# A change to a kernel

A Trainium2 kernel in Tile. Each change is traced through the code before it is run; then its result is given, and at the end why.

## The inputs

From the reference program:

~~~python
D_MODEL = 1024
BATCH = 1
SEQ = 2048
DEPTH = 1
N_Q_HEADS = 16
N_KV_HEADS = 2
HEAD_DIM = 64
Q_GROUP = N_Q_HEADS // N_KV_HEADS
ATTN_WIDTH = N_Q_HEADS * HEAD_DIM
KV_WIDTH = N_KV_HEADS * HEAD_DIM
WINDOW = 128
BLOCK = 128
NEG_INF = -1e30
NUM_BUCKETS = 32
MAX_DISTANCE = 128
POOL_WINDOWS = (2, 4, 8, 16)
N_POOL_GROUPS = 4
POOL_WIDTH = D_MODEL
POOL_GROUP_WIDTH = POOL_WIDTH // N_POOL_GROUPS
DEEPNORM_ALPHA = (2 * DEPTH) ** 0.25
DEEPNORM_BETA = (8 * DEPTH) ** -0.25
LN_EPS = 1e-5
SPLITS = (ATTN_WIDTH, KV_WIDTH, KV_WIDTH, ATTN_WIDTH, POOL_WIDTH, POOL_WIDTH, D_MODEL, D_MODEL)
IN_WIDTH = sum(SPLITS)
kernel_name = "hybrid_swa_sink_pool_deepnorm_adaln"
_drawn_inputs = setup_inputs
def setup_inputs(seed: int = 0) -> dict:
    key = jax.random.key(seed)
    ks = jax.random.split(key, 16)
    f32 = jnp.float32
    n = lambda k, shape: jax.random.normal(k, shape, f32)
    return {
        "x": n(ks[0], (BATCH, SEQ, D_MODEL)),
        "c": n(ks[1], (BATCH, D_MODEL)),
        "rel_bias": 0.5 * n(ks[2], (NUM_BUCKETS, N_Q_HEADS)),
        "w_ada": 0.1 * D_MODEL ** -0.5 * n(ks[3], (DEPTH, D_MODEL, 3 * D_MODEL)),
        "b_ada": 0.01 * n(ks[4], (DEPTH, 3 * D_MODEL)),
        "w_in": D_MODEL ** -0.5 * n(ks[5], (DEPTH, D_MODEL, IN_WIDTH)),
        "sinks": n(ks[6], (DEPTH, N_Q_HEADS)),
        "w_pool_mix": POOL_GROUP_WIDTH ** -0.5 * n(ks[7], (DEPTH, N_POOL_GROUPS, POOL_GROUP_WIDTH, POOL_GROUP_WIDTH)),
        "pool_scale": 1.0 + 0.1 * n(ks[8], (DEPTH, POOL_WIDTH)),
        "w_attn_proj": DEEPNORM_BETA * ATTN_WIDTH ** -0.5 * n(ks[9], (DEPTH, ATTN_WIDTH, D_MODEL)),
        "w_pool_proj": DEEPNORM_BETA * POOL_WIDTH ** -0.5 * n(ks[10], (DEPTH, POOL_WIDTH, D_MODEL)),
        "w_out": DEEPNORM_BETA * D_MODEL ** -0.5 * n(ks[11], (DEPTH, D_MODEL, D_MODEL)),
        "ln_gain": 1.0 + 0.02 * n(ks[12], (DEPTH, D_MODEL)),
        "ln_bias": 0.02 * n(ks[13], (DEPTH, D_MODEL)),
    }
def setup_inputs(seed=0):
    import zlib
    import numpy as np
    out = dict(_drawn_inputs(seed))
    spreads = {}
    factors = {'c': 4.439,
     'rel_bias': 8.0,
     'w_ada': 4.447,
     'b_ada': 8.0,
     'sinks': 8.0,
     'pool_scale': 7.063,
     'w_attn_proj': 3.191,
     'ln_gain': 2.89,
     'ln_bias': 2.747}
    for name, (base, spread) in spreads.items():
        noise = np.random.default_rng([zlib.crc32(name.encode()), seed]).standard_normal(out[name].shape)
        drawn = base * np.exp(spread * noise) if base else spread * noise
        out[name] = __import__('jax').numpy.asarray(drawn.astype(out[name].dtype))
    for name, factor in factors.items():
        out[name] = (out[name] * factor).astype(out[name].dtype)
    return out
~~~

## The kernel

This version passes the check below. Parts that the changes do not touch are left out, as marked.

~~~python
import math
from contextlib import ExitStack
from itertools import cycle
import numpy as np
import concourse.bass as bass
import concourse.tile as tile
from concourse import mybir
from concourse.masks import make_identity
from concourse._compat import with_exitstack
F32 = mybir.dt.float32
F32R = mybir.dt.float32r
AF = mybir.ActivationFunctionType
ALU = mybir.AluOpType
PSUM = bass.MemoryType.PSUM
DRAM = bass.MemoryType.DRAM
P = 128
D = 1024
S = 2048
KT = D // P
CH = 512
NCH = S // CH
NB = CH // P
HEADS = 16
HD = 64
# ... lines 25 to 30 left out
POOL_W = (2, 4, 8, 16)
# ... lines 32 to 70 left out
):
    nc = tc.nc
    pe, act, dve, pool, sp = (Ordered(tc, e) for e in (nc.tensor, nc.scalar, nc.vector, nc.gpsimd, nc.sync))
    dp = ctx.enter_context(tc.tile_pool(name="dp", bufs=1, space=DRAM))
    cp = ctx.enter_context(tc.tile_pool(name="cp", bufs=1))
    ps = ctx.enter_context(tc.tile_pool(name="ps", bufs=1, space=PSUM))
    wp = ctx.enter_context(tc.tile_pool(name="wp", bufs=1))
# ... lines 78 to 80 left out
    sets = {n: set_tile(n) for n in ("B11", "T1", "B21")}
    ident = cp.tile([P, P], F32, name="ident")
    mod = cp.tile([P, 24], F32, name="mod")
# ... lines 84 to 86 left out
    fix = cp.tile([P, 4, 16], F32, name="fix")
    mhalf = cp.tile([P, 1], F32, name="mhalf")
    warm = cp.tile([P, 1], F32, name="warm")
    wmix_d = dp.tile([KT, P, KT, P], F32, name="wmix_d")
    e_d = dp.tile([HEADS, ET], F32, name="e_d")
    e_rep = dp.tile([P, HEADS, ET], F32, name="e_rep")
    gate_d = dp.tile([KT, P], F32, name="gate_d")
    def set_store(name):
        return {n: dp.tile([2, P, 2, CH], F32, name=f"{name}_{n}") for n in set_names}
    u1_d = set_store("u1")
    wo_d = set_store("wo")
    ain_d = [set_store(f"ain{s}") for s in range(2)]
    pin_d = [set_store(f"pin{s}") for s in range(2)]
    gates_d = {n: dp.tile([2, KT, 2, P, CH], F32, name=f"{n}_d") for n in ("ag", "pg", "ma", "mp")}
    q_d = dp.tile([2, KT, 2, 2, P, CH], F32, name="q_d")
# ... lines 102 to 107 stand in the diff
    def cols2(t, n):
        return t[:, n * D : (n + 1) * D]
    def as32(ap):
        return ap.bitcast(F32)
    def low(engine, dst, src, hi):
        engine.tensor_tensor(dst, src, as32(hi), ALU.subtract)
    def mm(*args, **kw):
        pe.matmul(*args, **kw)
    def mm3(acc, whi, wlo, uhi, ulo, start, stop, **kw):
        mm(acc, whi, uhi, start=start, stop=False, **kw)
# ... lines 118 to 134 stand in the diff
        def weights(self):
            return wp.tile([P, 4, CH], F32, tag="W", bufs=2, name="W")
        def last(self, own):
            return (self.t if own else wp).tile([P, CH], F32, tag="A22", bufs=2, name="A22")
        def split(self):
            return wp.tile([P, D], F32R, tag="wset", bufs=4, name="w_set")
        def turn_of(self, ring):
            return next(self.turns[ring]) if ring in self.turns else None
        def spare(self, dt=F32):
            room = self.turn_of("spare")
            if room is not None:
                return room
            return self.t.tile([P, D], dt, tag="spare", bufs=self.bufs["spare"], name="spare")
        def own(self, name="x", dt=F32, tag="x"):
# ... lines 149 to 157 stand in the diff
        a, d = eng
        t = sets[name]
        a.copy(t[:, i, 0, :], src)
        low(d, t[:, i, 1, :], src, t[:, i, 0, :])
    def put(store, name, i, src):
        sp.dma_start(store[name][i // 2, :, i % 2, :], src)
    def sums_to(ph, store, i, load, work):
# ... lines 165 to 167 left out
        def fetch():
            b.extend((ph.spare(), ph.spare()))
            b.reverse()
            for r in (1, 0):
                load(b[r], r)
        def sub(out, a, c):
            return lambda: pool.tensor_tensor(x(*out), x(*a), x(*c), ALU.subtract)
        todo = [(0, fetch), (2, lambda: work(b[0], 0)), (2.5, lambda: work(b[1], 1))]
# ... lines 176 to 181 left out
        for at, name, z in (
            (3.2, "B11", (0, 0)), (3.4, "B21", (1, 0)), (3.5, "B22", (1, 1)),
            (6.5, "T1", (0, 1)), (7.5, "T2", (1, 1)), (8.5, "T4", (1, 0)), (9, "T3", (0, 0)),
        ):
            todo.append((at, lambda name=name, z=z: put(store, name, i, x(*z))))
        return sorted(todo, key=lambda t: t[0])
    class Quad:
        def __init__(self, srcs, consume):
            self.srcs, self.consume = srcs, consume
        def load_w(self, ph, q=nc.sync, a12=True):
# ... lines 192 to 197 left out
        def load_last(self, ph, own, q=nc.sync):
            self.a22 = ph.last(own)
            q.dma_start(self.a22, self.srcs[1][:, CH:])
        def load(self, ph, own, q=nc.sync, a12=True):
# ... lines 202 to 215 left out
        def late(self, e=nc.gpsimd):
            x = self.w
            e.tensor_tensor(x[:, 3, :], x[:, 3, :], x[:, 1, :], ALU.subtract)
        def first(self):
            return self.w[:, 0:2]
        def second(self):
            return self.w[:, 1::2]
        def third(self):
            return self.w[:, 2:4]
    def halves(hi, lo):
        return [(hi[:, x * CH : (x + 1) * CH], lo[:, x * CH : (x + 1) * CH]) for x in range(2)]
    def by_two(t):
        return t.rearrange("p (a c) -> p a c", a=2)
    def pair_split(ph, raw, a=nc.scalar, d=nc.vector):
        hi, lo = ph.split(), ph.split()
        a.copy(by_two(hi), raw)
        low(d, by_two(lo), raw, by_two(hi))
        return halves(hi, lo)
    def half_split(ph, raw, a=nc.scalar, d=nc.vector):
        s = ph.split()
        hi, lo = s[:, 0:CH], s[:, CH:]
# ... lines 237 to 243 stand in the diff
            cols = slice(i * P, (i + 1) * P)
            mm3(
                acc,
                hi[:, cols],
                lo[:, cols],
                t[:, i, 0, :],
                t[:, i, 1, :],
                first and i == 0,
# ... lines 252 to 264 stand in the diff
        st = []
# ... lines 266 to 272 stand in the diff
                q.late()
                product(c, w[1], "T2")
            else:
                nc.vector.tensor_tensor(c, c, copy[0], ALU.add)
                nc.scalar.copy(p5, b)
            tick()
            nc.vector.tensor_tensor(b, c, p5, ALU.add)
            if not copy:
                product(a, w[0], "B21")
            tick()
            q.consume(ph, 0, 0, a)
            st.append((q, b, c, p5))
# ... lines 285 to 312 left out
    now, due = [0], []
    def defer(ticks, f):
        due.append((now[0] + ticks, len(due), f))
    def run_due(every=False):
        while due and (every or any(d[0] <= now[0] for d in due)):
            d = min(due, key=lambda d: d[:2])
            due.remove(d)
            d[2]()
    def ring(ph, groups, opened, hooks, nxt, after):
        pos = [0, 0]
        def tick():
            for f in hooks.get((pos[0], pos[1]), ()):
                f()
            for f in hooks.get((pos[0] - len(groups), pos[1]), ()):
                f()
            pos[1] += 1
            now[0] += 1
            run_due()
        for gi, grp in enumerate(groups):
            pos[:] = [gi, 0]
            own = gi % 2 == 0 and gi + 1 < len(groups)
            back(ph, grp, opened, (groups + [nxt])[gi + 1], own, tick)
            if gi + 1 < len(groups):
                opened = [front(ph, q, tick) for q in groups[gi + 1]]
# ... lines 337 to 363 stand in the diff
            hi, lo = ph.split(), ph.split()
# ... lines 365 to 378 stand in the diff
                z = seq[i + 2]
                defer(1, lambda z=z: z.load_w(ph, sp))
                defer(2, lambda z=z: z.load_last(ph, False, sp))
                defer(5, lambda z=z: z.sum1(pool))
            tick()
            more = i + 1 < len(quads)
# ... lines 385 to 401 stand in the diff
            gi, at = 0, int(start + offset)
            while gi + 1 < len(sizes) and at >= sizes[gi]:
                at -= sizes[gi]
                gi += 1
            assert at < sizes[gi]
            hooks.setdefault((gi, at), []).append(f)
    TURNS = (
        ("B11", 0, 3), ("T1", 1, 5), ("T2", 3, 7), ("B21", 4, 9), ("T3", 7, 11), ("B22", 8, 13), ("T4", 10, 16),
    )
    def turn_sets(store):
        todo = []
        def raw(name, half):
# ... lines 414 to 418 left out
        for name, at, then in TURNS:
# ... lines 420 to 427 left out
    def kv_quad(s):
        def keep_k(ph, t, src):
            hi, lo = ph.c("k_hi", F32R), ph.c("k_lo", F32R)
            nc.scalar.copy(hi, src)
            low(nc.vector, lo, src, hi)
            defer(2, lambda: [sp.dma_start(cols(k_d[s, :, n, :], t), as32(x)) for n, x in enumerate((hi, lo))])
        def turn_v(ph, t, vt):
            vtp = bank(("pt", "pv")[t]).rearrange("p (b a d) -> p b a d", b=NB, a=2)
            for b in range(NB):
                pe.transpose(vtp[:, b].rearrange("p a d -> p (a d)"), vt[:, b * P : (b + 1) * P], ident)
            hi, lo = (ph.c(n, F32R).rearrange("p (b a d) -> p b a d", b=NB, a=2) for n in ("v_hi", "v_lo"))
            nc.scalar.copy(hi, vtp)
            low(nc.vector, lo, vtp, hi)
            to = v_d[s, :, NB * t : NB * (t + 1)]
            defer(2, lambda: [sp.dma_start(to[:, :, :, n * HD : (n + 1) * HD], as32(x)) for n, x in enumerate((hi, lo))])
        def consume(ph, mi, t, src):
            if mi == 0:
                keep_k(ph, t, src)
# ... lines 446 to 452 stand in the diff
            hi, lo = ph.c("q_hi", F32R), ph.c("q_lo", F32R)
            on["act"].activation(hi, src, AF.Copy, scale=-0.125)
            on["dve"].scalar_tensor_tensor(lo, src, -0.125, as32(hi), ALU.mult, ALU.subtract)
            defer(2, lambda: [sp.dma_start(q_d[s, m + mi, t, n], as32(x)) for n, x in enumerate((hi, lo))])
        return Quad((win[TQ + m], win[TQ + m + 1]), consume)
    def gate_quad(s, name, base, m, full):
        def consume(ph, mi, t, src):
            g = ph.c("sig")
            on["act"].activation(g, src, AF.Tanh, scale=0.5)
            if full:
                on["dve"].scalar_tensor_tensor(g, g, 1.0, src, ALU.add, ALU.mult)
            defer(2, lambda: sp.dma_start(gates_d[name][s, m + mi, t], g))
# ... lines 465 to 472 left out
        return ph.t.tile([P, D], F32, tag=f"wide{i}", bufs=1, name=f"wide{i}")
# ... lines 474 to 517 left out
        for at, f in ((1, sums), (2, squares), (3, power), (4, scale), (6, store)):
# ... lines 519 to 521 left out
    def last_norm(row, z):
        st, mv, rs = (carry[:, row - 13, a:b] for a, b in ((0, 12), (12, 14), (14, 15)))
# ... lines 524 to 546 left out
    def bias_rows():
# ... lines 548 to 552 left out
        for b in range(BUCKETS):
# ... lines 554 to 556 left out
            lo_t, hi_t = 255 - int(ds[-1]), 255 - int(ds[0])
            n = hi_t - lo_t + 1
            assert n == len(ds)
            pool.tensor_scalar(
                et[:, lo_t : hi_t + 1], rel[:, b : b + 1].to_broadcast([HEADS, n]), -1.0, None, ALU.mult
            )
# ... lines 563 to 569 stand in the diff
        kvt, qts, bts = {}, {}, {}
        Es, Ls, pts, xs, pvs, outs, ags, kept = {}, {}, {}, {}, {}, {}, {}, {}
        def load_k(kv):
            k = kvt["k"] = tp.tile([P, 2, P + D], F32R, tag="kk", bufs=1, name="kk")
            mine = slice(kv * HD, (kv + 1) * HD)
            for half in range(2):
                at = slice(half * HD, (half + 1) * HD)
                if s:
                    sp.dma_start(as32(k[at, :, 0:P]), k_d[0, mine, :, D - P :])
                sp.dma_start(as32(k[at, :, P:]), k_d[s, mine])
        def load_v(kv):
            v = kvt["v"] = tp.tile([P, 2 * NB + 1, P], F32R, tag="vv", bufs=1, name="vv")
            if s:
                sp.dma_start(as32(v[:, 0]), v_d[0, :, 2 * NB - 1, kv])
            sp.dma_start(as32(v[:, 1:]), v_d[s, :, :, kv])
        def load_q(h):
# ... lines 586 to 599 stand in the diff
            if n < N:
                j = n // U
                Ls[n] = tp.tile([P, 2, 257], F32, tag="L", bufs=3, name="L")
                pool.tensor_copy(Ls[n][:, :, 256], nsink[:, 2 * j : 2 * j + 2])
        def k0_of(n):
            return P if s == 0 and n % U == 0 else 0
        def values(n):
            k0 = k0_of(n)
            pv = pvs[n] = bank("pv")[:, 0 : 2 * P].rearrange("p (h q) -> p h q", h=2)
            pair = xs.pop(n)
            todo = [(hf, x) for hf in range(k0 // P, 2) for x in pair]
            for i, (hf, x) in enumerate(todo):
                mm(pv, kvt["v"][:, n % U + hf, :], x[:, hf], start=i == 0, stop=i == len(todo) - 1)
        def scores(n):
            k0, b, q = k0_of(n), n % U, qts[n // 2]
            lg = bank("lg").rearrange("p (h k) -> p h k", h=2)
            at = n % 2 * P
            for h in range(2):
                for hl in range(2):
                    mm(
                        lg[:, h, k0:],
                        q[:, h, at : at + P],
                        kvt["k"][:, hl, b * P + k0 : (b + 2) * P],
                        start=h == 0 and hl == 0,
                        stop=hl == 1,
                        skip_group_check=True,
                    )
            return lg
        def transposes(n):
            L = Ls.pop(n)
            pt = ps.tile([P, 2, 2, P], F32, tag="pt", bufs=1, name="pt")
            for hf in range(k0_of(n) // P, 2):
                for h in range(2):
                    pe.transpose(pt[:, hf, h, :], L[:, h, hf * P : (hf + 1) * P], ident)
            return pt
        def finish(j, t):
            x, gate = outs[j, t], ags.pop((j, t))
            i, half = j // 2, j % 2
            pool.tensor_tensor(x, x, gate, ALU.mult)
            if (half, t) == (0, 1):
                b11 = outs[j, 0]
                pool.tensor_tensor(x, x, b11, ALU.subtract)
            if (half, t) != (1, 1):
                name = {(0, 0): "B11", (0, 1): "T1", (1, 0): "B21"}[half, t]
                defer(1, lambda: put(ain_d[s], name, i, x))
                return
            b11, t1, b21 = (outs.pop(z) for z in ((j - 1, 0), (j - 1, 1), (j, 0)))
            outs.pop((j, 1))
            pool.tensor_tensor(t1, x, t1, ALU.subtract)
            pool.tensor_tensor(b11, t1, b11, ALU.subtract)
            pool.tensor_tensor(b21, b21, t1, ALU.subtract)
# ... lines 651 to 675 stand in the diff
                nm = tp.tile([P, 2], F32, tag="nm", bufs=3, name="nm")
                sm = tp.tile([P, 2], F32, tag="sm", bufs=3, name="sm")
                for h in range(2):
                    dve.tensor_tensor_reduce(
                        L[:, h, e0:256],
                        lg[:, h, e0:],
                        bts[j][:, h, e0:],
                        1.0,
                        nsink[:, 2 * j + h : 2 * j + h + 1],
                        ALU.add,
# ... lines 686 to 688 left out
                    act.activation(
                        L[:, h, e0:257],
                        L[:, h, e0:257],
                        AF.Exp,
                        bias=nm[:, h : h + 1],
                        scale=-1.0,
# ... lines 695 to 700 stand in the diff
                if bb == 0:
                    outs[jj, tt] = tp.tile([P, CH], F32, tag="st", bufs=5, name="st")
                if bb == 1:
                    ags[jj, tt] = tp.tile([P, CH], F32, tag="ag", bufs=1, name="ag")
                    sp.dma_start(ags[jj, tt], gates_d["ag"][s, jj, tt])
                for h in range(2):
                    dve.tensor_tensor(
# ... lines 708 to 794 stand in the diff
        nc.vector.memset(fix[:, g, :], 1.0)
        for i in range(w - 1):
            nc.vector.memset(fix[:, g, i : i + 1], w / (i + 1.0))
    nc.scalar.activation(warm, mhalf, AF.Exp)
    rooms = {}
    def fold_parts(ph, g):
        m, r, w = [], [], []
        def fetch():
            for half in range(2):
                r.append(ph.spare())
                sp.dma_start(r[-1], wpt[g, half])
        def fetch_mix():
            sp.dma_start(rooms["w"][:, 2 * D :], mix[g])
        def split(half):
            if half == 0:
                m.extend(ph.own(n, F32R) for n in ("mhi", "mlo"))
                raw = rooms["w"][:, 2 * D :]
                act.copy(m[0], raw)
                low(dve, m[1], raw, m[0])
            w[:] = (cols2(rooms["k"], n) for n in range(2))
            act.copy(w[0], r[half])
            low(dve, w[1], r[half], w[0])
        accs = []
        def fold(half):
            mhi, mlo = m
            hi, lo = w
            for i in range(0, 4, 2):
                acc = bank("pt" if i else "pv").rearrange("p (e c) -> p e c", e=2)
                accs.append((4 * half + i, acc))
                for e in range(2):
                    for ct in range(2):
                        a0 = ct * CH + (i + e) * P
                        cols = slice(ct * 256, (ct + 1) * 256)
                        mm3(acc[:, e], hi[:, a0 : a0 + P], lo[:, a0 : a0 + P], mhi[:, cols], mlo[:, cols], ct == 0, ct == 1)
        def keep():
            for k, acc in accs:
                st = ph.c("st").rearrange("p (m e d) -> p m e d", m=2, e=2)
                act.copy(st.rearrange("p m e d -> p e m d"), acc.rearrange("p e (m d) -> p e m d", m=2))
                dst = wmix_d[2 * g : 2 * g + 2, :, k : k + 2, :].rearrange("m p k d -> p m k d")
                pool.dma_start(dst, st)
            accs.clear()
        return (
            (0, fetch),
            (2, fetch_mix),
            (4, lambda: split(0)),
            (5, lambda: fold(0)),
            (6, lambda: (keep(), split(1))),
            (7, lambda: fold(1)),
# ... lines 843 to 849 stand in the diff
            wa.append(ph.turn_of("extra"))
            sp.dma_start(wa[0], wada[m])
        def work():
            dve.tensor_tensor_reduce(
                wa[0], wa[0], cb, 1.0, mod[:, m : m + 1], ALU.mult, ALU.add, mod[:, m : m + 1]
            )
        return (0, fetch), (3, work)
    def chunk_quads(s):
        def gates(name, base, full):
            return {m: gate_quad(s, name, base, m, full) for m in range(0, KT, 2)}
        q = {m: q_quad(s, m) for m in range(0, KT, 2)}
# ... lines 861 to 869 stand in the diff
        sg = ph.t.tile([P, KT], F32, tag="sg", bufs=1, name="sg")
        cb = ph.t.tile([P, D], F32, tag="cb", bufs=1, name="cb")
        big = ph.t.tile([P, 2 * D], F32, tag="big", bufs=1, name="head_big")
        more_big = ph.t.tile([P, 2 * D + CH], F32, tag="big2", bufs=1, name="head_big2")
        small = ph.t.tile([P, 2 * D], F32, tag="small", bufs=1, name="head_small")
        early = [cp.tile([P, 4 * D], F32, tag=f"set_{n}", name=f"head_{n}") for n in ("T4", "T3", "B22")]
        places = [cols2(t, i) for t in early for i in range(4)] + [cols2(t, i) for t in (big, more_big) for i in range(2)]
        ws = [places[2 * k : 2 * k + 2] for k in range(KT)]
        late = [small[:, i * D : (i + 1) * D] for i in range(2)]
        sp.dma_start(ct, ccol)
        sp.dma_start(cb, c.partition_broadcast(P))
        act.dma_start(mod, bada)
# ... lines 882 to 884 left out
        sets["T2"] = set_tile("T2")
        act.activation(sg, ct, AF.Tanh, scale=0.5)
        dve.tensor_scalar(sg, sg, 0.5, 0.5, ALU.mult, ALU.add)
        dve.tensor_tensor(ct, ct, sg, ALU.mult)
        act.activation(late[0], cb, AF.Tanh, scale=0.5)
# ... lines 890 to 893 left out
        xs, ts, sums, starts = {}, {}, {}, []
# ... lines 895 to 937 left out
        def closing(k):
# ... lines 939 to 941 left out
            hi, lo = sets["T1"][:, k, 0, :], sets["T1"][:, k, 1, :]
            scale = mod[:, KT + k : KT + k + 1]
# ... lines 944 to 948 left out
        opened = [[bank(), bank(), None, None] for q in grp]
# ... lines 950 to 959 left out
        def first_pair(x):
            grp[x].sum1(dve)
            starts.append(pair_split(ph, grp[x].first(), act, dve))
            grp[x].mid(dve)
# ... lines 964 to 967 left out
        opening(1)
        difference(1)
        middle(0)
        modulate_x(1)
# ... lines 972 to 978 stand in the diff
            if name == "T2":
                product(c, w[1], name, True, i0, i1)
            else:
                product(a, w[0], name, False, i0, i1)
        for k in range(2, KT):
# ... lines 984 to 988 left out
            if k == 7:
                more(0, "T2", 0, 1)
# ... lines 991 to 1012 left out
        sets["T3"] = set_tile("T3")
# ... lines 1014 to 1018 left out
            sets["T4"] = set_tile("T4")
        def late_parts(name, c):
            return lambda: [parts(name, i, xs[4 + i][c]) for i in range(4)]
        sets["B22"] = set_tile("B22")
# ... lines 1023 to 1025 left out
    def planner(groups):
        hooks = {}
        def at(group, pos, f):
            hooks.setdefault((group, pos), []).append(f)
        return hooks, at
    def after_start(nxt):
        return nxt[0:2]
    turns = {}
    def first_chunk_start(ph, groups, nxt):
        opened, cb, rest = head(ph, groups[0])
# ... lines 1036 to 1038 left out
        ph.turns["spare"] = cycle([None, None] + [cols2(rooms["w"], n) for n in range(2)])
        ph.turns["extra"] = cycle([cols2(rooms["v"], n) for n in range(2)])
        hooks, at = planner(groups)
        for n, f in rest:
            at(0, n, f)
# ... lines 1044 to 1050 stand in the diff
    def second_chunk_start(ph, opened, groups, nxt):
        hooks, at = planner(groups)
        planned(hooks, turns["now"], False)
        cb = ph.t.tile([P, D], F32, tag="cb", bufs=1, name="cb")
        def gate_rows():
            dve.tensor_scalar(mod[:, 16:24], mod[:, 16:24], 0.5, None, ALU.mult)
            act.dma_start(gate_d.rearrange("k p -> p k"), mod[:, 16:24], allow_slow_non_contiguous=True)
            act.dma_start(cb, gate_d.rearrange("k p -> (k p)").partition_broadcast(P))
        at(0, 0, gate_rows)
        def load_wo(x, k):
            for n in range(2):
                sp.dma_start(cols(x, n), wout[k, n])
        for i in range(4):
            ks = (i, 4 + i)
            todo = sums_to(
# ... lines 1066 to 1069 left out
                lambda x, r: dve.tensor_tensor(x, x, cb, ALU.mult),
            )
            steps(hooks, groups, 2 + 4 * i, todo)
        ring(ph, groups, opened, hooks, nxt, False)
    def chunk_end(ph, s, opened, groups, nxt, store):
# ... lines 1075 to 1081 stand in the diff
                todo = sums_to(
                    ph,
                    u1_d,
                    i,
# ... lines 1086 to 1092 stand in the diff
    def pairs(make):
        return [[make(m), make(m + 2)] for m in (0, 4)]
    chunks = [chunk_quads(s) for s in range(2)]
    attn0 = pairs(lambda m: attn_quad(0, m))
    opened = None
# ... lines 1098 to 1118 stand in the diff
            phases.append((pairs(lambda m, s=s: pool_quad(s, m)), pin_d[s]))
        outs = [out_quad(k) for k in range(0, S // P, 2)]
        phases.append(([outs[i : i + 2] for i in range(0, 8, 2)], wo_d))
        for i, (groups, store) in enumerate(phases):
            hooks = {}
            planned(hooks, turns["now"], False)
            nxt = []
            if i + 1 < len(phases):
                turns["now"] = turn_sets(phases[i + 1][1])
                planned(hooks, turns["now"], True)
                nxt = phases[i + 1][0][0]
# ... lines 1130 to 1141 left out
            opened = ring(ph, groups, opened, hooks, nxt, bool(nxt))
        run_due(True)
_INS = ['xt', 'xr', 'c', 'ccol', 'relT', 'wadat', 'wada', 'bada', 'win', 'wpt', 'sinks', 'mix', 'pscale', 'wap', 'wpp', 'wout', 'gain', 'lnb']
_OUT = (S, D)
def kernel(**inputs):
# ... lines 1147 to 1178 left out
    for name in _INS:
        v = np.ascontiguousarray(laid[name])
        arrays[f"in_{name}_dram"] = v
        args.append(nc.dram_tensor(f"in_{name}_dram", v.shape, mybir.dt.from_np(v.dtype), kind="ExternalInput").ap())
    args.append(nc.dram_tensor("out_0_dram", _OUT, F32, kind="ExternalOutput").ap())
# ... lines 1184 to 1187 left out
~~~

## The check

Each version is built for the chip and then run in the instruction-level simulator with its race detector on. The run must end, and the outputs must be finite and agree with the reference within bounds. A version can fail by a data race, a semaphore race, a deadlock, NaN or inf, wrong values, a read of memory that it has not written, or a refusal by the build. The simulator fills memory that was never written with NaN and refuses most reads of bytes that still belong to an earlier tile. Tile gives a tile its slot at its first write; tiles of one tag take their slots in the order in which the code first writes them, while other ready work may be reordered; a deadlock over slots is found when the kernel is built.

## Change 1, to the kernel above

~~~diff
--- before.py
+++ after.py
@@ -102,6 +102,7 @@
     k_d = dp.tile([2, P, 2, D], F32, name="k_d")
     v_d = dp.tile([2, P, 2 * NB, 2, P], F32, name="v_d")
     px_d = dp.tile([KT, P, S], F32, name="px_d")
+    pw_d = dp.tile([KT, P, S], F32, name="pw_d")
     y_d = dp.tile([S // P, P, KT, P], F32, name="y_d")
     def cols(t, n):
         return t[:, n * CH : (n + 1) * CH]
@@ -118,17 +119,24 @@
         mm(acc, whi, ulo, start=False, stop=False, **kw)
         mm(acc, wlo, uhi, start=False, stop=stop, **kw)
     def bank(tag="mm"):
-        return ps.tile([P, CH], F32, tag=tag, bufs=5 if tag == "mm" else 1, name=tag)
+        if tag in ("c1", "pv"):
+            return phase_ps["now"].tile([P, CH], F32, tag=tag, bufs=phase_ps["pv"] if tag == "pv" else 1, name=tag)
+        return ps.tile([P, CH], F32, tag=tag, bufs=4 if tag == "mm" else 1, name=tag)
+    phase_ps = {}
     on = {"act": nc.scalar, "dve": nc.vector}
     def pin(flag):
         on.update({"act": act, "dve": dve} if flag else {"act": nc.scalar, "dve": nc.vector})
     class Pools:
         def __init__(self, name, **bufs):
             self.name, self.bufs, self.turns = name, bufs, {}
-            self.n = 0
+            self.n, self.fresh = 0, True
         def __enter__(self):
             self.stack = ExitStack()
             self.t = self.stack.enter_context(tc.tile_pool(name=self.name, bufs=1, reuse_waits="tile"))
+            phase_ps["now"] = self.stack.enter_context(
+                tc.tile_pool(name=self.name + "_ps", bufs=1, space=PSUM, reuse_waits="tile")
+            )
+            phase_ps["pv"] = self.bufs.get("pv", 1)
             return self
         def __exit__(self, *e):
             self.stack.close()
@@ -149,9 +157,9 @@
             return self.t.tile([P, CH], dt, tag=tag, bufs=self.bufs[tag], name=name)
         def c(self, name="c", dt=F32):
             self.n += 1
-            if "more" in self.bufs and self.n % (3 + self.bufs["more"]) >= 3:
+            if "more" in self.bufs and self.n % (4 + self.bufs["more"]) >= 4:
                 return self.own(name, dt, "more")
-            return wp.tile([P, CH], dt, tag="c", bufs=3, name=name)
+            return wp.tile([P, CH], dt, tag="c", bufs=4, name=name)
         def p(self, name):
             return wp.tile([P, CH], F32, tag="p", bufs=2, name=name)
     def split_set(name, i, src, eng):
@@ -237,7 +245,7 @@
         a.copy(hi, raw)
         low(d, lo, raw, hi)
         return hi, lo
-    def product(acc, w, name, first=False, i0=0, i1=4):
+    def product(acc, w, name, first=False, i0=0, i1=4, beat=None):
         t = sets[name]
         hi, lo = w
         for i in range(i0, i1):
@@ -252,13 +260,15 @@
                 i == 3,
                 skip_group_check=True,
             )
-    def front(ph, q, tick):
+            if beat:
+                beat()
+    def front(ph, q, tick, beat=None):
         w = pair_split(ph, q.first())
         q.mid()
         a, b = bank(), bank()
-        product(a, w[0], "B11", True)
+        product(a, w[0], "B11", True, beat=beat)
         tick()
-        product(b, w[1], "T1", True)
+        product(b, w[1], "T1", True, beat=beat)
         tick()
         return a, b, None, None
     def back(ph, grp, opened, nxt, own, tick):
@@ -266,7 +276,11 @@
         for x, (q, (a, b, c, w, *copy)) in enumerate(zip(grp, opened)):
             p5 = ph.p("p5")
             if w is None:
-                c = bank("mm" if x else "lg")
+                c = bank("c1" if x else "lg")
+                if x and ph.fresh:
+                    t = sets["B11"][:, 0, 0, :]
+                    mm(c, t[:, 0:P], t, start=True, stop=True, skip_group_check=True)
+                    ph.fresh = False
                 nc.scalar.copy(c, a)
                 nc.scalar.copy(p5, b)
                 w = pair_split(ph, q.second())[::-1]
@@ -337,27 +351,29 @@
         if after:
             return [front(ph, q, tick) for q in nxt]
         return None
-    def solos(ph, quads, nxt, beat):
+    def solos(ph, quads, nxt, beat, hooks):
         seq = quads + nxt
+        at = [0]
         def tick():
+            for f in hooks.get(at[0], ()):
+                f()
+            at[0] += 1
             now[0] += 1
             run_due()
-            beat()
         w = pair_split(ph, seq[0].first())
         seq[0].mid()
         for i, q in enumerate(quads):
             hi, lo = ph.split(), ph.split()
             act.copy(by_two(hi), q.second())
             low(dve, by_two(lo), q.second(), by_two(hi))
-            pool_late = q.late
-            pool_late(pool)
+            q.late(pool)
             ws = halves(hi, lo)[::-1]
             a, b = bank(), bank()
-            product(a, w[0], "B11", True)
+            product(a, w[0], "B11", True, beat=beat)
             c = bank()
             act.copy(c, a)
             tick()
-            product(b, w[1], "T1", True)
+            product(b, w[1], "T1", True, beat=beat)
             p5 = ph.p("p5")
             act.copy(p5, b)
             tick()
@@ -365,14 +381,14 @@
             act.copy(by_two(hi), q.third())
             low(pool, by_two(lo), q.third(), by_two(hi))
             wt = halves(hi, lo)[::-1]
-            product(c, ws[1], "T2")
+            product(c, ws[1], "T2", beat=beat)
             dve.tensor_tensor(b, c, p5, ALU.add)
             tick()
-            product(a, ws[0], "B21")
+            product(a, ws[0], "B21", beat=beat)
             q.consume(ph, 0, 0, a)
             tick()
             wl = half_split(ph, q.a22, act, dve)
-            product(c, wt[1], "T3")
+            product(c, wt[1], "T3", beat=beat)
             dve.tensor_tensor(p5, c, p5, ALU.add)
             q.consume(ph, 1, 1, p5)
             if i + 2 < len(seq):
@@ -385,17 +401,17 @@
             if more:
                 hi, lo = ph.split(), ph.split()
                 act.copy(by_two(hi), seq[i + 1].first())
-            product(b, wt[0], "B22")
+            product(b, wt[0], "B22", beat=beat)
             if more:
                 low(dve, by_two(lo), seq[i + 1].first(), by_two(hi))
                 seq[i + 1].mid(pool)
                 w = halves(hi, lo)
             q.consume(ph, 0, 1, b)
             tick()
-            product(c, wl, "T4")
+            product(c, wl, "T4", beat=beat)
             q.consume(ph, 1, 0, c)
             tick()
-        return [front(ph, q, tick) for q in nxt]
+        return [front(ph, q, tick, beat) for q in nxt]
     def steps(hooks, groups, start, todo, tail=()):
         sizes = [5 * len(g) + 2 * len(n) for g, n in zip(groups, groups[1:] + [tail])]
         for offset, f in todo:
@@ -446,7 +462,7 @@
             else:
                 vt = ph.c("vt")
                 nc.scalar.activation(vt, src, AF.Copy, scale=0.5)
-                defer(1, lambda: turn_v(ph, t, vt))
+                defer(2, lambda: turn_v(ph, t, vt))
         return Quad((win[TK], win[TV]), consume)
     def q_quad(s, m):
         def consume(ph, mi, t, src):
@@ -563,7 +579,7 @@
         pool.dma_start(e_d, et)
     def spread_bias(j):
         act.dma_start(e_rep[:, 2 * j : 2 * j + 2, :], e_d[2 * j : 2 * j + 2, :].partition_broadcast(P))
-    def overlay(ph, s, n_ticks):
+    def overlay(ph, s, n_slots):
         tp = ph.t
         U = 2 * NB
         N = KT * U
@@ -586,14 +602,14 @@
             if h >= N // 2:
                 return
             j, t, c = h // NB, h // 2 % 2, h % 2
-            q = qts[h] = tp.tile([P, 2, 2 * P], F32R, tag="qs", bufs=3, name="qs")
+            q = qts[h] = tp.tile([P, 2, 2 * P], F32R, tag="qs", bufs=2, name="qs")
             for n in range(2):
                 src = q_d[s, j, t, n][:, c * 2 * P : (c + 1) * 2 * P].rearrange("(h d) c -> d h c", h=2)
                 sp.dma_start(as32(q[n * HD : (n + 1) * HD]), src)
         def load_bias(j):
             if j >= KT:
                 return
-            bt = bts[j] = tp.tile([P, 2, 2 * P], F32, tag="bt", bufs=2, name="bt")
+            bt = bts[j] = tp.tile([P, 2, 2 * P], F32, tag="bt", bufs=1, name="bt")
             e_src = e_rep[:, 2 * j : 2 * j + 2, :]
             sp.dma_start(bt, bass.AP(e_src.tensor, e_src.offset + P - 1, [[HEADS * ET - 1, P], [ET, 2], [1, 2 * P]]))
         def new_l(n):
@@ -651,25 +667,25 @@
             for name, z in (("B22", x), ("T2", t1), ("T3", b11), ("T4", b21)):
                 defer(1, lambda name=name, z=z: put(ain_d[s], name, i, z))
         def step(n):
+            lg = scores(n) if n < N else None
+            pt = transposes(n - 2) if 0 <= n - 2 < N else None
             if n - 3 in xs:
                 values(n - 3)
-            lg = scores(n) if n < N else None
-            pt = transposes(n - 2) if 0 <= n - 2 < N else None
             if n - 1 in Es:
                 E, e0, sm = Es.pop(n - 1)
                 dve.reciprocal(sm, sm)
                 act.activation(E[:, 0, e0:256], E[:, 0, e0:256], AF.Copy, scale=sm[:, 0:1])
                 dve.tensor_scalar(E[:, 1, e0:256], E[:, 1, e0:256], sm[:, 1:2], None, ALU.mult)
-            o2 = None
-            if n - 3 in pvs:
-                o2 = tp.tile([HD, 2, P], F32, tag="o2", bufs=1, name="o2")
-                act.copy(o2, pvs[n - 3][HD:])
             if pt is not None:
                 h0 = k0_of(n - 2) // P
                 hi = tp.tile([P, 2, 2, P], F32R, tag="pth", bufs=1, name="pth")
                 lo = tp.tile([P, 2, 2, P], F32R, tag="ptl", bufs=1, name="ptl")
                 xs[n - 2] = hi, lo
                 act.copy(hi[:, h0:], pt[:, h0:])
+            o2 = None
+            if n - 3 in pvs:
+                o2 = tp.tile([HD, 2, P], F32, tag="o2", bufs=1, name="o2")
+                act.copy(o2, pvs[n - 3][HD:])
             if lg is not None:
                 j, e0 = n // U, k0_of(n)
                 L = Ls[n]
@@ -695,6 +711,8 @@
                         accum_out=sm[:, h : h + 1],
                     )
                 Es[n] = L, e0, sm
+            if pt is not None:
+                low(dve, lo[:, h0:], pt[:, h0:], hi[:, h0:])
             if o2 is not None:
                 pv = pvs.pop(n - 3)
                 jj, tt, bb = (n - 3) // U, (n - 3) // NB % 2, (n - 3) % NB
@@ -708,87 +726,97 @@
                         outs[jj, tt][h * HD : (h + 1) * HD, bb * P : (bb + 1) * P], pv[0:HD, h, :], o2[:, h, :], ALU.add
                     )
                 if bb == NB - 1:
-                    finish(jj, tt)
-            if pt is not None:
-                low(dve, lo[:, h0:], pt[:, h0:], hi[:, h0:])
+                    defer(1, lambda: finish(jj, tt))
+            if n < N and n % 2 == 0:
+                load_q(n // 2 + 1)
+            if n < N and n % U == U - 1:
+                load_bias(n // U + 1)
             new_l(n + 1)
-            if n < N and n % 2 == 0:
-                load_q(n // 2 + 2)
-            if n < N and n % U == 2:
-                load_bias(n // U + 1)
-        at = [0, 0.0, 2]
+        at = [0, 0.0, 10]
+        rate = (N + 3) / (n_slots - 32.0)
         def beat():
             n, credit, rest = at
-            at[1] += N / (n_ticks - 10.0)
             if rest:
                 at[2] -= 1
-            elif at[1] >= 1 and n < N + 3:
+                return
+            at[1] += rate
+            if at[1] >= 1 and n < N + 3:
                 step(n)
                 at[0] += 1
                 at[1] -= 1
                 if n == N // 2 - 1:
                     load_k(1)
-                    at[2] = 2
+                    at[2] = 8
                 if n == N // 2 + 2:
                     load_v(1)
-                    at[2] = 1
+                    at[2] = 5
         def finish_up():
             while at[0] < N + 3:
                 step(at[0])
                 at[0] += 1
+            run_due(True)
         load_k(0)
+        load_q(0)
+        load_bias(0)
         load_v(0)
-        for h in range(2):
-            load_q(h)
-        load_bias(0)
         new_l(0)
         return beat, finish_up
+    def window_jobs(ph, s, m):
+        g, w, C2 = m // 2, POOL_W[m // 2], CH // 2
+        def part(c):
+            c0 = (4 * s + c) * C2
+            job = {}
+            def fetch():
+                vb = job["v"] = ph.t.tile([P, 16 + C2], F32, tag="vb", bufs=1, name="vb")
+                if c0:
+                    sp.dma_start(vb, px_d[m, :, c0 - 16 : c0 + C2])
+                else:
+                    pool.memset(vb[:, 0:16], 0.0)
+                    sp.dma_start(vb[:, 16:], px_d[m, :, 0:C2])
+            def window():
+                cur, k = job["v"], 1
+                while k < w:
+                    nx = ph.t.tile([P, 16 + C2], F32, tag="nxt", bufs=2, name="nxt")
+                    lo_t = 16 - (w - 2 * k)
+                    pool.tensor_tensor(nx[:, lo_t:], cur[:, lo_t:], cur[:, lo_t - k : 16 + C2 - k], ALU.add)
+                    cur, k = nx, 2 * k
+                if not c0:
+                    pool.tensor_tensor(cur[:, 16:32], cur[:, 16:32], fix[:, g, :], ALU.mult)
+                job["s"] = cur[:, 16:]
+            def less():
+                pl = job["s"]
+                dve.scalar_tensor_tensor(pl, pl, 1.0 / w, job["v"][:, 16:], ALU.mult, ALU.subtract)
+            def keep():
+                sp.dma_start(pw_d[m, :, c0 : c0 + C2], job["s"])
+            return (0, fetch), (1, window), (2, less), (3, keep)
+        return [part(c) for c in range(4)]
     def pool_job(ph, s, m, t, kept):
-        g, w, job = m // 2, POOL_W[m // 2], {}
-        i, half = m // 2, m % 2
+        i, half, job = m // 2, m % 2, {}
         def fetch():
-            vb = job["v"] = ph.t.tile([P, 16 + CH], F32, tag="vb", bufs=2, name="vb")
-            c0 = (2 * s + t) * CH
-            if c0:
-                sp.dma_start(vb, px_d[m, :, c0 - 16 : c0 + CH])
-            else:
-                pool.memset(vb[:, 0:16], 0.0)
-                sp.dma_start(vb[:, 16:], px_d[m, :, 0:CH])
+            x = kept[m, t] = ph.own("st", tag="st")
+            sp.dma_start(x, cols(pw_d[m], 2 * s + t))
             job["g"] = ph.own("pg", tag="pg")
             sp.dma_start(job["g"], gates_d["pg"][s, m, t])
-        def window():
-            cur, k = job["v"], 1
-            while k < w:
-                nx = ph.t.tile([P, 16 + CH], F32, tag="nxt", bufs=3, name="nxt")
-                lo_t = 16 - (w - 2 * k)
-                pool.tensor_tensor(nx[:, lo_t:], cur[:, lo_t:], cur[:, lo_t - k : 16 + CH - k], ALU.add)
-                cur, k = nx, 2 * k
-            if s == 0 and t == 0:
-                pool.tensor_tensor(cur[:, 16:32], cur[:, 16:32], fix[:, g, :], ALU.mult)
-            job["s"] = cur
         def gated():
-            pl, x = job["s"][:, 16:], ph.own("st", tag="st")
-            dve.scalar_tensor_tensor(pl, pl, 1.0 / w, job["v"][:, 16:], ALU.mult, ALU.subtract)
-            dve.tensor_tensor(x, pl, job["g"], ALU.mult)
-            kept[half, t] = x
+            x = kept[m, t]
+            dve.tensor_tensor(x, x, job["g"], ALU.mult)
             if (half, t) == (0, 1):
-                dve.tensor_tensor(x, x, kept[0, 0], ALU.subtract)
+                dve.tensor_tensor(x, x, kept[m, 0], ALU.subtract)
         def sums():
-            x = kept[half, t]
+            x = kept[m, t]
             if (half, t) != (1, 1):
                 put(pin_d[s], {(0, 0): "B11", (0, 1): "T1", (1, 0): "B21"}[half, t], i, x)
                 return
-            b11, t1, b21 = kept[0, 0], kept[0, 1], kept[1, 0]
+            b11, t1, b21 = kept[m - 1, 0], kept[m - 1, 1], kept[m, 0]
             dve.tensor_tensor(t1, x, t1, ALU.subtract)
             dve.tensor_tensor(b11, t1, b11, ALU.subtract)
             dve.tensor_tensor(b21, b21, t1, ALU.subtract)
             put(pin_d[s], "B22", i, x)
         def stores():
             if (half, t) == (1, 1):
-                for name, z in (("T2", kept[0, 1]), ("T3", kept[0, 0]), ("T4", kept[1, 0])):
+                for name, z in (("T2", kept[m - 1, 1]), ("T3", kept[m - 1, 0]), ("T4", kept[m, 0])):
                     put(pin_d[s], name, i, z)
-                kept.clear()
-        return (0, fetch), (3, window), (5, gated), (6, sums), (7, stores)
+        return (0, fetch), (2, gated), (3, sums), (4, stores)
     make_identity(nc, ident)
     nc.vector.memset(mhalf, -0.5)
     for g, w in enumerate(POOL_W):
@@ -843,7 +871,7 @@
             (8, keep),
         )
     def modulate(u, k):
-        dve.tensor_scalar(u, u, mod[:, 8 + k : 9 + k], mod[:, k : k + 1], ALU.mult, ALU.add)
+        act.activation(u, u, AF.Identity, bias=mod[:, k : k + 1], scale=mod[:, KT + k : KT + k + 1])
     def gate_modulation(ph, m, cb):
         wa = []
         def fetch():
@@ -861,9 +889,9 @@
         x = {m: mix_quad(s, m) for m in range(0, KT, 2)}
         ag, pg = gates("ag", TAG, True), gates("pg", TPG, True)
         ma, mp = gates("ma", TMA, False), gates("mp", TMP, False)
-        start = [[kv_quad(s), q[0]], [ag[0], pg[0]]]
-        alone = [q[2], ag[2], q[4], ag[4], q[6], ag[6], pg[2], x[0], x[2], x[4], x[6], pg[4], pg[6]]
-        end = [[ma[0], ma[2]], [ma[4], ma[6]], [mp[0], mp[2]], [mp[4], mp[6]]]
+        start = [[kv_quad(s), ag[0]], [q[0], mp[0]]]
+        alone = [q[2], ag[2], x[0], x[2], q[4], ag[4], x[4], q[6], ag[6], x[6], ma[0], ma[2], ma[4]]
+        end = [[pg[0], pg[2]], [pg[4], pg[6]], [ma[6], mp[2]], [mp[4], mp[6]]]
         return start, alone, end
     def head(ph, grp):
         ct = ph.t.tile([P, KT], F32, tag="ct", bufs=1, name="ct")
@@ -972,7 +1000,7 @@
         first_pair(1)
         def second_pair(x):
             o, u2 = opened[x], ph.p("u2")
-            o[2:] = bank("mm" if x else "lg"), pair_split(ph, grp[x].second(), act, dve)[::-1], u2
+            o[2:] = bank("c1" if x else "lg"), pair_split(ph, grp[x].second(), act, dve)[::-1], u2
             act.copy(u2, o[0])
         def more(x, name, i0, i1):
             a, b, c, w, _ = opened[x]
@@ -1044,7 +1072,7 @@
         for j in range(KT):
             at(0, 7 + j // 4, lambda j=j: spread_bias(j))
         for g in range(4):
-            steps(hooks, groups, (3, 7, 11, 15)[g], fold_parts(ph, g))
+            steps(hooks, groups, (6, 9, 12, 15)[g], fold_parts(ph, g))
         for i in range(8):
             steps(hooks, groups, 6 + 2 * i, gate_modulation(ph, 2 * KT + i, cb))
         ring(ph, groups, opened, hooks, nxt, False)
@@ -1075,7 +1103,7 @@
         hooks, at = planner(groups)
         kept = {}
         for n in range(2 * KT):
-            steps(hooks, groups, 3 * n, pool_job(ph, s, n // 2, n % 2, kept), nxt)
+            steps(hooks, groups, (17 + 3 * n // 2) if n < 8 else (32 + 9 * (n - 8) // 4), pool_job(ph, s, n // 2, n % 2, kept), nxt)
         if s == 0:
             for i in range(4):
                 ks = (i, 4 + i)
@@ -1086,7 +1114,7 @@
                     lambda x, r, ks=ks: sp.dma_start(x, xt[1, ks[r]]),
                     lambda x, r, ks=ks: modulate(x, ks[r]),
                 )
-                steps(hooks, groups, (0, 9, 18, 27)[i], todo)
+                steps(hooks, groups, (0, 5, 15, 25)[i], todo)
         turns["now"] = turn_sets(store)
         planned(hooks, turns["now"], True)
         return ring(ph, groups, opened, hooks, nxt, True)
@@ -1098,21 +1126,26 @@
     for s in range(2):
         start, alone, end = chunks[s]
         if s == 0:
-            with Pools("g0", spare=2, x=3) as ph:
+            with Pools("g0", spare=2, x=2) as ph:
                 first_chunk_start(ph, start, alone)
         else:
             with Pools("g1", spare=9) as ph:
                 second_chunk_start(ph, opened, start, alone)
-        with Pools(f"o{s}") as ph:
+        with Pools(f"o{s}", pv=2) as ph:
             pin(True)
-            beat, finish_up = overlay(ph, s, 7 * len(alone) + 4)
-            opened = solos(ph, alone, end[0], beat)
+            beat, finish_up = overlay(ph, s, 4 * (7 * len(alone) + 4))
+            hooks = {}
+            for m in range(KT):
+                for c, part in enumerate(window_jobs(ph, s, m)):
+                    for at, f in part:
+                        hooks.setdefault(25 + 8 * m + 2 * c + at, []).append(f)
+            opened = solos(ph, alone, end[0], beat, hooks)
             finish_up()
             pin(False)
-        with Pools(f"e{s}", spare=4, pg=2, st=5) as ph:
+        with Pools(f"e{s}", spare=4, pg=2, st=8, more=1) as ph:
             nxt, store = (attn0[0], ain_d[0]) if s else (chunks[1][0][0], u1_d)
             opened = chunk_end(ph, s, opened, end, nxt, store)
-    with Pools("mix", spare=1, more=2) as ph:
+    with Pools("mix", spare=1, more=1) as ph:
         phases = []
         for s in range(2):
             phases.append((pairs(lambda m, s=s: attn_quad(s, m)) if s else attn0, ain_d[s]))
~~~

### Trace

1. Inventory of the hunks.
- New DRAM `pw_d`.
- `bank`: `mm` goes from 5 to 4 slots; `c1` and `pv` move to a per-phase PSUM pool. `Pools` gains `fresh` and `phase_ps`; tag `c` goes from 3 to 4 slots.
- `product`, `front`: `beat` is called per weight slice. `back`: `c1`, with a dummy matmul once per phase.
- `solos`: `hooks` per tick.
- `turn_v` is deferred 2.
- `overlay`: `qs` 2, `bt` 1, reordered `step`, deferred `finish`, new rate and rests.
- `window_jobs` is new; `pool_job` reads `pw_d`.
- `modulate` moves to ScalarE. Quad order, fold times, pool-job times and pool sizes change.

2. PSUM banks. `ps` holds `mm` 4, `lg` 1, `pt` 1, so 6. The `g` phases add `c1` 1 and `pv` 1: 8. The `o` phases add `pv` 2, and `solos` and `front` take only `bank()`, so 8. The `e` and mix phases show `c1` only. Every count fits 8 banks.

3. Do written-bits break for `c1`? `nc.scalar.copy(c, a)` is followed by `product(..., "T2")` without start. The Trainium skill's PSUM page says ScalarE writes do not set the bits, so a bit left clear makes the matmul overwrite. `values` in an `o` phase starts groups over 256 of 512 columns, so that bank is left with clear bits. The dummy `mm(c, t[:, 0:P], t, start=True, ...)` writes all 512 columns before the copy, once per phase, and nothing else in the phase owns that bank. In `head`, `c1` gets no dummy, but `product(c, w[1], name, True, ...)` starts it. `fresh` is still True in g0's second group, where the dummy precedes a copy that overwrites its data. Closed by the `ph.fresh` block.

4. Bits of `lg` and `mm`. The last `scores(63)` has k0 = 0: h=0 starts and covers 256 columns, h=1 covers the rest, so all 512 are set for the next `back`. The four `mm` slots are all first used by the two `[bank(), bank(), ...]` entries of `head` with full-width starts. In `solos` three slots go per quad: a second quad's `b` and `c` need slots whose `consume` was issued in the previous quad. No slot is released later than it is needed.

5. Beats. 13 quads x 28 + 16 = 380 = `n_slots`. The rate is 67/348 = 0.1925, a step each 5 or 6 beats; rests are 10 + 8 + 5 = 23. The last step, n = 66, falls near beat 371, so `finish_up` normally has no steps left and only flushes.

6. Does the deferred `finish` strand `ag` (1 slot)? bb == 3 at one step; the next `ags` tile is written two steps later, at least 10 beats. A tick comes each 4 beats, so `finish` is issued first. For `st` (5 slots), the tile five places on begins 5 steps (about 26 beats) after bb == 3; `finish` and its `put` are out within 8 beats. `jj, tt` are locals of one `step` call, so the lambda holds the right pair. `run_due(True)` flushes before the pool closes.

7. Slots in `step`. `load_q(n // 2 + 1)` at even n replaces the tile last read by `scores(n - 1)`: two slots are enough. `load_bias` at n % 8 == 7 follows that step's `tensor_tensor_reduce`: one is enough. `new_l(n + 1)` takes the slot of L(n-2), transposed earlier in step n. `values(n-3)` is issued before the new `pth`/`ptl` writes. `low` is still before the next step's `pt`. `load_v(1)` comes after step 34, whose `values` is n = 31.

8. Are q and ag written before they are loaded? `q[0]` is now in the last start group, with no fronts after it. `load_q(0)` reads `q_d[s,0,0]`, from `consume(ph, 0, 0, a)` inside the first loop of `back`; several ticks follow, more than the deferral of 2. Half t=1 is loaded at step 2, about beat 26, after pending stores have run. `q[4]` (index 4) ends at beat 140, load_q(16) is at step 30, about beat 171. `q[6]` ends at 224 against about 267. `ag[2]` ends at 56 against about 119; `ag[4]` at 168 against about 213; `ag[6]` at 252 against about 298. All are ordered as DRAM writes before reads.

9. Windows. `x[0]` occupies ticks 14 to 20 and m = 0 fetches at 25; `x[2]` 21 to 27 against 41; `x[4]` 42 to 48 against 57; `x[6]` 63 to 69 against 73. The store in `mix_quad` is left out; a delay of 2 like its siblings fits. The last hook is 25 + 56 + 6 + 3 = 90, within 95 ticks. For w = 16: k=1 lo=2 reads [1:271]; k=2 lo=4 reads [2:270]; k=4 lo=8 reads [4:268]; k=8 lo=16 reads [8:264]; lengths agree and nothing below the previous lo is read. For c0 = 0 the memset and DMA fill `vb` entirely. `vb` with one slot: `less` of part c and `fetch` of c+1 share a tick, with `less` appended first; likewise `keep` before the next `window` for `nxt`.

10. `pool_job`. `pg[0]`, `pg[2]` finish in ticks 0 to 9, stores by about 12, first fetch at 17. `pg[4]`, `pg[6]` finish by tick 23, stores by about 26, n = 8 fetches at 32. `st` with 8 slots: n = 8 needs tile 0, whose last store is at 21 + 4 = 25; n = 12 at 41 needs tile 4, released at 31. `pg` with 2: n = 2 at 20 needs n = 0's `gated` at 19. The last job, 47 + 4 = 51, is within 56. B11 (20), T1 (21), B21 (23) are put before the in-place sums at 24.

11. g0 folding with `x=2`. Fold g ends `fold(1)` at start + 7 and fold g+1 does `split(0)` at its start + 4: both 13, and g's entry is appended first. `keep` at 14 precedes the next `fold(0)` at 14. `rooms["w"]` columns: g1's `split(1)` and g3's `fetch` share 15, in that order. The last step, 23, is inside 14 + 10. `turn_v` runs at ticks 6 and 10 of the first group, ahead of the first `fold(0)` at 11, so it takes neither `pv` nor `pt` between a fold and its keep.

12. `modulate`: scale and bias are [P,1] fp32 columns and KT + k = 8 + k; the affine form is what ScalarE computes. `sums_to` at 0, 5, 15, 25 takes 2 printed spares each, of 4; the last ends at 34.

13. SBUF. In bytes, `c` adds 2048 everywhere. `o` drops 4096 (`qs`, `bt`) and adds 3 x 1088 = 3264, net +1216. g0 and mix are balanced at 0. `e` falls. g1 grows 2048 on visible 40 KiB, smaller than `o`. The total cannot be formed from the printed lines, so this stays a modest risk.

14. Weighing. No fault was found. The riskiest new access is the fetch of `px_d` for m = 6 at tick 73, and the hook time `25 + 8 * m + 2 * c + at` closes it; `c1` accumulation is closed by the dummy matmul. Remaining doubt lies in SBUF space and the omitted lines of `back` and `mix_quad`. The forecast is a pass.

Verdict before the run: it passes the check (chance of passing: 77 in 100).

### Result

The version passed the check. It also gave the right result on a Trainium2 chip.

## Why change 1 passed

A near version deadlocked:

~~~text
DeadlockException: Deadlock detected!
Tile vb_2877 (needed by I-2878, InstMemset from kernel.py::47) is waiting for a slot of tag 'vb' (without tag= or offset=, a tile's tag is its name) of pool 'o0' (bufs=1); all of that tag's slots are held by vb_2749.
Tile q_hi_2936 (needed by I-2938, InstActivation from kernel.py::47) is waiting for a slot of tag 'c' of pool 'wp' (bufs=4); all of that tag's slots are held by q_hi_2804, q_hi_2870, q_lo_2805, q_lo_2871.
If the tiles on a line above must be live at the same time, raise bufs= for their tag or give some of them another tag.
  line 1213, in kernel: with _tile.TileContext(nc) as tc:
~~~

From that version to this one:

~~~diff
--- before.py
+++ after.py
@@ -130,5 +130,5 @@
         def __init__(self, name, **bufs):
             self.name, self.bufs, self.turns = name, bufs, {}
-            self.n = 0
+            self.n, self.fresh = 0, True
         def __enter__(self):
             self.stack = ExitStack()
@@ -278,4 +278,8 @@
             if w is None:
                 c = bank("c1" if x else "lg")
+                if x and ph.fresh:
+                    t = sets["B11"][:, 0, 0, :]
+                    mm(c, t[:, 0:P], t, start=True, stop=True, skip_group_check=True)
+                    ph.fresh = False
                 nc.scalar.copy(c, a)
                 nc.scalar.copy(p5, b)
@@ -785,5 +789,5 @@
             def keep():
                 sp.dma_start(pw_d[m, :, c0 : c0 + C2], job["s"])
-            return (0, fetch), (2, window), (3, less), (4, keep)
+            return (0, fetch), (1, window), (2, less), (3, keep)
         return [part(c) for c in range(4)]
     def pool_job(ph, s, m, t, kept):
~~~

The place most easily broken is `vb`, which has `bufs=1` and is fetched anew every two ticks (`25 + 8 * m + 2 * c + at`). Its holder is last read in `less`. The tuple `(0, fetch), (1, window), (2, less), (3, keep)` puts part c's `less` in the same hook tick as part c+1's `fetch`. Part c was appended first, so the slot's last reader is issued before its next writer.

The near version had `(2, window), (3, less), (4, keep)`. There the next `fetch` came one tick before the `less` that frees the slot. The message shows it: vb_2877, needed by a memset, waits for the slot held by vb_2749. That memset sits under `if c0: ... else`, so the fetch is part 0 of a new m, following part 3 of the one before.

The message also shows q_hi_2936 waiting for tag `c`, held by older q_hi and q_lo tiles. The likely link, which the message does not spell out: the `vb` load on `sp` stands ahead of the deferred `q_d` stores that free tag `c`, while `less` stands on `dve` behind work that needs `q_hi`. The deciding rule comes from the message and the code: on the `Ordered` engines, a tile's slot must not be awaited ahead of the work that releases it where that work needs, directly or through other slots, something that stands behind the waiting instruction.

The trace in hindsight. The forecast was right. Step 9 decided it: "`less` of part c and `fetch` of c+1 share a tick, with `less` appended first" names what the tuple hunk changed from the deadlocked version; the diff's other hunks, `fresh` in `Pools` and the dummy matmul in `back`, touch neither tag `vb` nor tag `c`. Step 14 then ranked the `px_d` fetch as the riskiest access, although the one-slot `vb` had the thinner margin.

One number is false. Step 8 says `ag[4]` is loaded at "about 213"; step 36 is the 37th, 37 x 348 / 67 = 192.2, so beat 193, plus 23 rests gives 216. The order still holds against 168.

Step 9's store in `mix_quad` and step 13's space total rested on left-out lines. The pass settles that the build found room and that the simulator met no unwritten read there.

To carry over. When jobs sharing a one-slot tag are laid out on a tick schedule over in-order engines, check for each pair of neighbours that the old tile's last reader is issued before the new tile's first writer, including the order of appends inside one tick and the step from one group of jobs to the next.
